# A change to a kernel

A Trainium2 kernel in raw Bass. Each change is traced through the code before it is run; then its result is given, and at the end why.

## The inputs

From the reference program:

~~~python
D_MODEL = 1024
BATCH = 1
SEQ = 256
DEPTH = 1
GRID_W = 64
CTX_LEN = 256
N_HEADS = 4
D_KEY = D_MODEL // 2
D_VAL = D_MODEL
HEAD_K = D_KEY // N_HEADS
HEAD_V = D_VAL // N_HEADS
DECAY_RANK = 16
DECAY_TAU = 16.0
CHUNK = 64
D_CONV = D_MODEL
CONV_W = 3
D_FF = ((-(-8 * D_MODEL // 3)) + 255) // 256 * 256
EPS = 1e-6
IN_SPLITS = (D_KEY, D_KEY, D_VAL, D_VAL, 2 * DECAY_RANK, D_CONV, D_CONV, D_CONV, D_MODEL, D_MODEL)
N_IN = sum(IN_SPLITS)
Q_BLOCK = 128
D_FF_2 = 2816
FFN_RES_WEIGHT = 0.5
ADA_SUBLAYERS = 3
ADA_WIDTH = ADA_SUBLAYERS * 3 * D_MODEL
MLA_HEADS = 8
MLA_Q_RANK = 256
MLA_KV_RANK = 128
MLA_NOPE = 64
MLA_ROPE = 32
MLA_V = 64
ROPE_THETA = 10000.0
CA_HEADS = 8
CA_HEAD_DIM = 64
CA_LEFT_CHUNKS = 8
CA_BAND = CA_LEFT_CHUNKS + 1
MAX_REL_DIST = 256
CA_WIDTH = CA_HEADS * CA_HEAD_DIM
MLA_OUT_WIDTH = MLA_HEADS * MLA_V
W_IN_COLS = MLA_Q_RANK + MLA_KV_RANK + MLA_ROPE + 3 * CA_WIDTH + 2 * D_MODEL
NEG_INF = -1e30
_drawn_inputs = setup_inputs
def setup_inputs(seed=0):
    out = dict(first_inputs(seed))
    for name, value in second_inputs(seed + 1).items():
        if name != "x":
            out[name + "_2"] = value
    return out
def setup_inputs(seed=0):
    import zlib
    import numpy as np
    out = dict(_drawn_inputs(seed))
    spreads = {}
    factors = {'ctx': 2.909,
     'c_ctx': 4.092,
     'b_ada': 4.261,
     'g_mix': 6.292,
     'w_dec_up': 3.168,
     'b_dec': 38.377,
     'g_head': 64.0,
     'g_ffn': 29.118,
     'g_final': 2.794,
     'mla_q_norm_2': 8.0,
     'mla_kv_norm_2': 3.252,
     'rel_bias_2': 4.617,
     'ffn2_norm_2': 3.999}
    for name, (base, spread) in spreads.items():
        noise = np.random.default_rng([zlib.crc32(name.encode()), seed]).standard_normal(out[name].shape)
        drawn = base * np.exp(spread * noise) if base else spread * noise
        out[name] = __import__('jax').numpy.asarray(drawn.astype(out[name].dtype))
    for name, factor in factors.items():
        out[name] = (out[name] * factor).astype(out[name].dtype)
    return out
~~~

## The kernel

This version passes the check below. Parts that the changes do not touch are left out, as marked.

~~~python
import math
from contextlib import ExitStack
import concourse.bass as bass
from concourse import mybir
F32 = mybir.dt.float32
F32R = mybir.dt.float32r
U32 = mybir.dt.uint32
I32 = mybir.dt.int32
ALU = mybir.AluOpType
ACT = mybir.ActivationFunctionType
AX = mybir.AxisListType
P = 128
D = 1024
T = 256
TT = T // P
KD = D // P
EPS = 1e-6
H1, HK, HV = 4, 128, 256
RANK = 16
CH = 64
NC = T // CH
DFF = 2816
NF = DFF // 256
H2 = 8
NOPE, ROPE, VD = 64, 32, 64
HR = ROPE // 2
QH = NOPE + ROPE
NEG = -1e30
QR, KVR = 256, 128
UC = 256
RING = 3
# ... lines 32 to 38 left out
P2 = ([("ql", 0), ("kl", 0), ("cq", 0), ("cq", 1), ("uq", 0), ("ck", 0), ("ck", 1), ("ukv", 0), ("cv", 0), ("cv", 1)]
      + [(s, n) for s in ("ga2", "gb2") for n in range(4)]
      + [("bra", n) for n in range(2)] + [("brb", n) for n in range(2)] + [("out2", n) for n in range(4)])
N1, N2, NFF = len(P1), len(P2), 3 * NF
# ... lines 43 to 49 stand in the diff
TOKEN_MAJOR = ("v", "g", "mix_out", "ql", "kl", "cv", "out2")
# ... lines 51 to 57 stand in the diff
        elif kind in ("bra", "brb"):
            b = [4, 5] if m % 2 == 0 else [6, 7]
# ... lines 60 to 71 left out
    for kind, _ in plan:
        if kind in DVE_EVACS:
# ... lines 74 to 81 left out
JOBS = []
# ... lines 83 to 85 left out
NJ = len(JOBS)
ADA = []
# ... lines 88 to 91 left out
NADA1, NADAF = 20, 10
# ... lines 93 to 95 left out
GATE_UNITS = [0, 20, 24, 36, 48]
NORM_UNITS = {2: (4, 8), 3: (12, 16), 4: (28, 32), 5: (40, 44)}
VEC = {"g_mix": 0, "g_ffn": 8, "ffn1_norm_2": 16, "mix_norm_2": 24, "ffn2_norm_2": 32,
       "b_dec": 40, "w_conv": 48, "mla_q_norm_2": 72, "mla_kv_norm_2": 74}
NVEC = 75
BROWS = 48 + 72
ADA1_STEP = {2 * n + 3: n for n in range(NADA1)}
ADA2_STEP = {2 * n + 1: n for n in range(12)}
def build(nc, a, out, stop=9):
    LIMIT = {1: N1 + 2, 2: N1 + NFF + 2, 3: BASE_P2 + 2, 4: BASE_P2 + N2 + 2}.get(stop, UNITS)
    with ExitStack() as ctx:
        def sb(name, shape, dt=F32):
            return ctx.enter_context(nc.sbuf_tensor(name, shape, dt))
        def sem(name):
            return ctx.enter_context(nc.semaphore(name))
        X = sb("X", [P, TT, D])
        raw = [sb(f"raw{i}", [P, KD * UC]) for i in range(RING)]
        whi = [sb(f"whi{i}", [P, KD * UC], F32R) for i in range(RING)]
        wlo = [sb(f"wlo{i}", [P, KD * UC], F32R) for i in range(RING)]
        ada_raw = sb("ada_raw", [P, KD, UC])
        A_hi = sb("A_hi", [P, KD, T], F32R)
        A_lo = sb("A_lo", [P, KD, T], F32R)
        B_hi = sb("B_hi", [P, KD, T], F32R)
        B_lo = sb("B_lo", [P, KD, T], F32R)
        KB = 256
        arena = sb("arena", [P, 87 * KB])
        ones = sb("ones", [P, P])
        bank = [ctx.enter_context(nc.psum_tensor(f"bank{i}", [P, 512], F32)) for i in range(8)]
# ... lines 124 to 133 left out
        ident = at(85, P)
# ... lines 135 to 142 left out
        vec = cols(80)
        bcol = cols(BROWS)
        c3 = cols(KD, 3)
        shift = cols(2, KD)
        scale = cols(2, KD)
# ... lines 148 to 153 left out
        mhalf = cols(4)
        cos = cols(TT, HR)
        sin = cols(TT, HR)
        acc = at(0, 20 * UC)
        GR = at(20, D)
        ada0 = [at3(8 * j, KD, UC) for j in range(8)]
        ctxX = at3(64, TT, D)
        craw = at3(81, 3, KD)
# ... lines 162 to 168 stand in the diff
        v_c = at3(32, TT, D)
# ... lines 170 to 182 left out
        S = [at3(68, 2, HV), at3(70, 2, HV)]
# ... lines 184 to 198 left out
        sF = at(40, 512)
        hF = at(42, 512)
# ... lines 201 to 214 left out
        U = at(72, 2048)
# ... lines 216 to 234 left out
        hi_ready = sem("hi_ready")
        lo_ready = sem("lo_ready")
        unit_used = sem("unit_used")
# ... lines 238 to 240 left out
        dve_chain = sem("dve_chain")
        pool_chain = sem("pool_chain")
        ada_landed = sem("ada_landed")
        ada_mac = sem("ada_mac")
        start_ada = [sem(f"start_ada{j}") for j in range(8)]
        c_in = sem("c_in")
        c_silu = sem("c_silu")
        vec_in = sem("vec_in")
        x_in = [sem("x_in0"), sem("x_in1")]
        dec_in = sem("dec_in")
        xr_in = sem("xr_in")
# ... lines 252 to 260 stand in the diff
        as_done = sem("as_done")
# ... lines 262 to 266 left out
        xn_done = sem("xn_done")
        tr_done = sem("tr_done")
        h_done = sem("h_done")
        hhi_done = sem("hhi_done")
        hlo_done = sem("hlo_done")
# ... lines 272 to 276 left out
        scan_done = sem("scan_done")
# ... lines 278 to 297 left out
        vlo_done = sem("vlo_done")
# ... lines 299 to 302 left out
        onlo_done = sem("onlo_done")
        mg_done = sem("mg_done")
        mghi_done = sem("mghi_done")
# ... lines 306 to 311 stand in the diff
        lat_n = sem("lat_n")
# ... lines 313 to 325 left out
        jt_sb = sem("jt_sb")
# ... lines 327 to 331 left out
        olo_done = sem("olo_done")
# ... lines 333 to 341 left out
        evac_sem = {"act": act_evac, "dve": dve_evac}
# ... lines 343 to 349 stand in the diff
            w1, w2 = a["w_in"][0], a["w_in_2"][0]
            first = {"dd": (w1, DD0), "k": (w1, K0), "v": (w1, V0), "q": (w1, Q0), "g": (w1, G0), "cb": (w1, CB0),
# ... lines 352 to 374 left out
        def _(sp):
            def load_unit(u, kind, n):
# ... lines 377 to 380 left out
                sp.dma_start(dst, src).then_inc(landed[ring(u)], 16)
            def load_ada(n):
                if n:
                    sp.wait_ge(ada_mac, KD * n)
                sp.dma_start(ada_raw[:], ada_source(n)).then_inc(ada_landed, 16)
            def load_ffn(f):
                w_in, w_out = ffn_w[f]
                u0 = BASE_FFN[f]
# ... lines 389 to 411 stand in the diff
                sp.dma_start(craw[:, s, :], src.rearrange("(p k) -> p k", k=KD)).then_inc(c_in, 16)
            for j in range(8):
                sp.dma_start(ada0[j], a["w_ada"][0].rearrange("(p k) n -> p k n", k=KD)[:, :, UC * j:UC * j + UC])\
                    .then_inc(start_ada[j], 16)
                if j == 3:
                    sp.dma_start(ctxX, a["ctx"].rearrange(tok, p=P)).then_inc(x_in[0], 16)
                    sp.dma_start(X[:], a["x"].rearrange(tok, p=P)).then_inc(x_in[1], 16)
# ... lines 419 to 425 stand in the diff
                if (kind, n) == ("gla_out", 0):
                    sp.wait_ge(on_done, 8)
                    sp.dma_start(Xr, a["x"].rearrange(tok, p=P)).then_inc(xr_in, 16)
            if stop >= 2:
                load_ffn(0)
                sp.wait_ge(x_ready, 2)
                for q, name in enumerate(("g_final", "final_norm_2")):
                    if q == 0:
                        sp.dma_start(finrow[q], a[name].partition_broadcast(P)).then_inc(fin_in, 16)
# ... lines 435 to 456 left out
            for t in range(TT):
                if stop >= 5:
                    sp.wait_ge(out_done, t + 1)
                    sp.dma_start(yv[:, t, :], XN[:, t, :]).then_inc(stored, 16)
                else:
                    sp.wait_ge(x_ready, 2 * stop)
                    sp.dma_start(yv[:, t, :], X[:, t, :]).then_inc(stored, 16)
            sp.wait_ge(stored, 32)
        def norm_source(n):
# ... lines 466 to 471 stand in the diff
            return {6: half, 7: 2 + half, 8: 4 + half, 9: 6 + half}.get(n2)
        def job_slot(n2, half):
# ... lines 474 to 480 left out
        def _(pool):
            n_chain = [0]
            def link(ins):
                n_chain[0] += 1
                ins.then_inc(pool_chain, 1)
                pool.wait_ge(pool_chain, n_chain[0])
# ... lines 487 to 489 left out
            def gate_bias(r):
                blk, c0 = ADA[GATE_UNITS[r]]
                b = a["b_ada"] if blk == 0 else a["b_ada_2"]
                pool.dma_start(GR, b[0, c0:c0 + D].partition_broadcast(P)).then_inc(gr_in, 16)
            def norm(n):
                for t in range(TT):
                    c = 2 * n + t
                    pool.wait_ge(sq_done, c + 1)
                    root(rstd[:, c:c + 1], ss[:, c:c + 1], D).then_inc(rstd_done, 1)
            def full_norm(q):
                for t in range(TT):
# ... lines 501 to 516 stand in the diff
            link(nc.gpsimd.affine_select(out=causal[0][:, CH:P], in_=causal[0][:, CH:P], compare_op=ALU.is_ge,
                                         fill=0.0, base=-CH, pattern=[[0, CH]], channel_multiplier=1))
            link(nc.gpsimd.affine_select(out=causal[1][:, 0:CH], in_=causal[1][:, 0:CH], compare_op=ALU.is_ge,
                                         fill=0.0, base=CH - 1, pattern=[[0, CH]], channel_multiplier=-1))
# ... lines 521 to 528 stand in the diff
                pool.wait_ge(ex_done, g + 1)
                lo, edge = (slice(0, T - 1), slice(T - 1, T)) if d == 0 else (slice(1, T), slice(0, 1))
# ... lines 531 to 569 left out
        def _(act):
            n_chain = [0]
            def link(ins):
                n_chain[0] += 1
                ins.then_inc(act_chain, 1)
                act.wait_ge(act_chain, n_chain[0])
            def run(o, i, f=ACT.Copy, **kw):
                return nc.scalar.activation(o, i, f, **kw)
            def split(u, i=0):
                if isinstance(i, int) and u + 3 * i >= LIMIT:
# ... lines 580 to 586 stand in the diff
                    if n < 2:
# ... lines 588 to 592 left out
                    src = (ctxX if n == 0 else X)[:, t, :]
                    run(junk, src, ACT.Square, accum_out=ss[:, 2 * n + t:2 * n + t + 1]).then_inc(sq_done, 1)
            def modulate(n):
# ... lines 596 to 611 stand in the diff
                b = BANKS1[u]
                act.wait_ge(unit_used, u + 1)
                two = slice(2 * n, 2 * n + 2)
                b3 = [bank[x][:].rearrange("p (m t) -> p m t", m=2) for x in b]
                if kind == "dd":
                    run(ddT[:, 0], b3[0][0:RANK])
                    run(ddT[:, 1], b3[1][0:RANK]).then_inc(act_evac, 1)
# ... lines 619 to 686 left out
            def head_squares():
                act.wait_ge(o_mm, 1)
                for t in range(TT):
# ... lines 690 to 693 left out
                                  accum_out=oss[:, j:j + 1])
# ... lines 695 to 724 stand in the diff
                act.wait_ge(ang_done, 1)
# ... lines 726 to 728 left out
                def evac2(n2):
                    kind, n = P2[n2]
                    b = BANKS2[n2]
                    act.wait_ge(unit_used, BASE_P2 + n2 + 1)
# ... lines 733 to 768 left out
                for n2 in range(N2):
# ... lines 770 to 782 left out
                    for half in range(2):
# ... lines 784 to 789 left out
                        if slot is not None and slot < NJ:
                            j = slot
                            kind, t, heads = JOBS[j]
                            K = P * (t + 1)
# ... lines 794 to 811 left out
            def merge_high(kk, m):
                g = 2 * kk + m
                act.wait_ge(ot_tr, g + 1)
# ... lines 815 to 820 stand in the diff
                src = bass.AP(tensor=v.tensor, offset=0, ap=[[P, n], [1, P]])
                act.dma_start(vrows[r0:r0 + n, :], src).then_inc(vec_in, 16)
# ... lines 823 to 841 stand in the diff
                    evac1(u - 1)
                split(u + 2)
# ... lines 844 to 872 left out
        def _(pe):
            def mm(o, l, r, start, stop, **kw):
                return nc.tensor.matmul(o, l, r, start=start, stop=stop, **kw)
            def three(o, w, x, n, stat_w, first, last, **kw):
                (wh, wl), (xh, xl) = w, x
                for j, (p, q) in enumerate(((wh, xh), (wh, xl), (wl, xh))):
# ... lines 879 to 890 stand in the diff
                        ws = ms if w0 is None else slice(w0, w0 + P)
                        w, xx = (wh[:, k, ws], wl[:, k, ws]), (x[0][:, k, :], x[1][:, k, :])
                    ins = three(o, w, xx, k, not token_major, k == 0, k == KD - 1)
                return ins
# ... lines 895 to 911 stand in the diff
                pe.wait_ge(gr_in, 16 * (r + 1))
# ... lines 913 to 916 left out
                if n is not None:
                    pe.wait_ge(ada_mac, KD * (NORM_UNITS[n][1] + 4))
# ... lines 919 to 927 left out
            def gla(slot):
# ... lines 929 to 934 left out
                q3, k3, qo3 = pair3(q_in), pair3(k_in), pair3(q_out)
                if r == 0:
                    if g == 0:
                        pe.wait_ge(dec_in, 16)
                        pe.wait_ge(act_evac, EV1[6][1])
                    for s in range(2):
                        for h in range(2):
                            c = HK * (2 * p + h)
                            ins = mm(bank[6 + s][:, T * h:T * h + T], wdec[:, d, c:c + HK], ddT[:, 1 - s, d, :],
# ... lines 944 to 983 left out
            def scan_step(g, n):
# ... lines 985 to 994 left out
                if n < 3:
# ... lines 996 to 998 left out
                                 v_l[rows, t, v0:v0 + HV], True, True)
# ... lines 1000 to 1014 stand in the diff
                    for t in range(TT):
                        for x in range(2):
                            for k in range(2):
                                ts, cs = slice(P * t, P * t + P), slice(512 * x, 512 * x + 512)
# ... lines 1019 to 1055 stand in the diff
                        kind, t, heads = JOBS[slot]
                        K = P * (t + 1)
                        if slot:
                            pe.wait_ge(js_sb, slot)
# ... lines 1060 to 1100 left out
                for n2, (kind, n) in enumerate(P2):
                    u = BASE_P2 + n2
                    b = BANKS2[n2]
# ... lines 1104 to 1111 stand in the diff
                        wh = whi[s][:, 0:nk * w].rearrange("p (k w) -> p k w", k=nk)
                        wl = wlo[s][:, 0:nk * w].rearrange("p (k w) -> p k w", k=nk)
                        for t in range(TT):
                            ts = slice(P * t, P * t + P)
                            for x in range(2):
                                cs = slice(x * w // 2, (x + 1) * w // 2)
# ... lines 1118 to 1120 left out
                                                k == 0, k == nk - 1)
# ... lines 1122 to 1135 stand in the diff
                                            (B_hi[:, 4 * kk + k, :], B_lo[:, 4 * kk + k, :]), k, True,
# ... lines 1137 to 1146 stand in the diff
                    if kind == "ukv":
# ... lines 1148 to 1166 left out
            def after_half(n2, half, job, out_group):
# ... lines 1168 to 1184 left out
                slot = job_slot(n2, half)
                if slot is not None:
                    if slot == 0:
                        pe.wait_ge(qk_sb, 8)
                        pe.wait_ge(act_evac, EV2[P2.index(("ukv", 0))][1])
# ... lines 1190 to 1216 stand in the diff
                if kind == "gla_out" and n == 0:
# ... lines 1218 to 1235 stand in the diff
                        ins.then_inc(unit_used, 1)
# ... lines 1237 to 1263 left out
        def _(dve):
            n_chain = [0]
            def link(ins):
                n_chain[0] += 1
                ins.then_inc(dve_chain, 1)
                dve.wait_ge(dve_chain, n_chain[0])
            def tt(o, x, y, op):
                return nc.vector.tensor_tensor(o, x, y, op)
# ... lines 1272 to 1277 left out
            def rest(o, x, hi):
                return tt(o, x, hi.bitcast(F32), ALU.subtract)
# ... lines 1280 to 1293 stand in the diff
                    ins.then_inc(ada_mac, 1)
            def columns(n, b, gain, bias0, src):
                dve.wait_ge(as_mm, max(1, n))
                for s in src:
                    if n < 2:
                        v = bank[b][:, 0:32].rearrange("p (k s) -> p k s", s=2)
                        sh, sc = v[:, 0:KD, s], v[:, KD:2 * KD, s]
                    else:
                        sh, sc = bank[b][:, 0:KD], bank[b][:, KD:2 * KD]
                    tt(shift[:, s, :], sh, bcol[:, bias0:bias0 + KD], ALU.add)
                    link(tt(scale[:, s, :], sc, bcol[:, bias0 + KD:bias0 + 2 * KD], ALU.add))
                    ins = stt(scale[:, s, :], scale[:, s, :], 1.0, vec[:, gain:gain + KD], ALU.add, ALU.mult)
                ins.then_inc(as_done, 1)
# ... lines 1307 to 1312 left out
            def norm(n):
                src, dst = (ctxX if n == 0 else X), norm_source(n)
                for t in range(TT):
                    c = 2 * n + t
                    dve.wait_ge(rstd_done, c + 1)
                    ts(dst[:, t, :], src[:, t, :], rstd[:, c:c + 1], None, ALU.mult).then_inc(xn_done, 1)
# ... lines 1319 to 1324 left out
            def evac1(u):
# ... lines 1326 to 1369 left out
                elif kind == "gla_out":
                    T = (T0, T1)[n % 2]
# ... lines 1372 to 1381 left out
            def residual(u, n, b, count, old):
                T = (T0, T1)[n % 2].rearrange("p (t d) -> p t d", t=TT)
# ... lines 1384 to 1388 left out
                tt(T, bank[b][:].rearrange("p (t d) -> p t d", t=TT), g, ALU.mult).then_inc(dve_evac, 1)
# ... lines 1390 to 1394 left out
            def gla(slot):
                g, r = divmod(slot, 8)
                if g >= 4:
                    return
                d, p, order = gla_pass(g)
                if r == 0:
                    for s, M, E in ((0, k_in, k_ctx), (1, q_out, k_out)):
                        dve.wait_ge(z_abs, 2 * g + s + 1)
                        for h in range(2):
# ... lines 1404 to 1453 left out
            def norm_heads():
                dve.wait_ge(gh_in, 16)
                for t in range(TT):
                    dve.wait_ge(orstd_done, t + 1)
                    for h in range(H1):
                        stt(on[:, t, HV * h:HV * h + HV], bank[2 * t + h // 2][:, HV * (h % 2):HV * (h % 2) + HV],
# ... lines 1460 to 1475 stand in the diff
                        n1 = NADA1 + NADAF * f
# ... lines 1477 to 1503 stand in the diff
                    link(ins)
                    for x in range(2):
                        cs = slice(512 * x, 512 * x + 512)
# ... lines 1507 to 1525 left out
            def second():
# ... lines 1527 to 1624 left out
                for n2 in range(N2):
# ... lines 1626 to 1657 left out
                    if n2 in ADA2_STEP:
                        n = ADA_P2 + ADA2_STEP[n2]
                        p = UC * ada_pos(n)
                        adapt(n, 0, acc[:, p:p + UC], ADA[n][0])
# ... lines 1662 to 1669 stand in the diff
            split(1)
# ... lines 1671 to 1687 left out
            if stop >= 2:
                norm(2)
                norm_low(2)
# ... lines 1691 to 1700 stand in the diff
                norm(5)
                norm_low(5)
                ffn(2)
def turn_parts():
    left, parts = 2 * math.pi, []
    for _ in range(4):
        e = math.floor(math.log2(left))
        step = 2.0 ** (e - 7)
# ... lines 1709 to 1733 left out
~~~

## The check

Each version is built for the chip and then run in the instruction-level simulator with its race detector on. The run must end, and the outputs must be finite and agree with the reference within bounds. A version can fail by a data race, a semaphore race, a deadlock, NaN or inf, wrong values, a read of memory that it has not written, or a refusal by the build. The simulator fills memory that was never written with NaN and refuses most reads of bytes that still belong to an earlier tile.

## Change 1, to the kernel above

~~~diff
--- before.py
+++ after.py
@@ -43,7 +43,6 @@
 BASE_P1 = 0
 BASE_FFN = [N1, N1 + NFF, N1 + 2 * NFF + N2]
 BASE_P2 = N1 + 2 * NFF
-ADA_RUNS = [[(0, 4), (4, 10)], [(0, 10)], [(0, 10)]]
 UNITS = N1 + 3 * NFF + N2
 DUAL = ("dd", "k", "v")
 GLA_U0, GLA_U1 = P1.index(("cb", 0)), P1.index(("conv_out", 3))
@@ -51,7 +50,9 @@
 def unit_banks(base, plan):
     banks, held, before = [], {}, []
     for n, (kind, m) in enumerate(plan):
-        if kind in DUAL:
+        if n == 0:
+            b = [1, 7] if kind == "dd" else [0]
+        elif kind in DUAL:
             b = [4, 5] if n % 2 == 0 else [6, 7]
         elif kind in ("uq", "ukv"):
             b = [0, 1, 2, 3]
@@ -162,7 +163,6 @@
         vrows = at(82, P)
         brows = at(82.5, P)
         c_e = at3(83, 3, KD)
-        arow = ada_raw[0:2, :, :].rearrange("p a b -> p (a b)")
         ddT = arena[0:RANK, 20 * KB:24 * KB].rearrange("p (s d t) -> p s d t", s=2, d=2)
         v_l = at3(24, TT, D)
         on = v_l
@@ -252,9 +252,8 @@
         u_in = sem("u_in")
         pos_in = sem("pos_in")
         gr_in = sem("gr_in")
+        ident_done = sem("ident_done")
         consts = sem("consts")
-        ada0_mm = sem("ada0_mm")
-        ada0_row = sem("ada0_row")
         vec_tr = sem("vec_tr")
         vec_done = sem("vec_done")
         as_mm = sem("as_mm")
@@ -306,6 +305,7 @@
         mglo_done = sem("mglo_done")
         silu_done = sem("silu_done")
         prod_done = sem("prod_done")
+        half_down = sem("half_down")
         fhi_done = sem("fhi_done")
         flo_done = sem("flo_done")
         lat_rs = sem("lat_rs")
@@ -343,7 +343,23 @@
         def ring(u):
             return u % RING
         def landings(u, i=0):
-            return 16 * (u // RING + 1) + 16 * i
+            return lin(16, i, 16 * (u // RING + 1))
+        def lin(a, i, b):
+            if isinstance(i, tuple):
+                return i[0] * (3 * a) + (a * i[1] + b)
+            return a * i + b
+        def feed_forward_steps(eng, f, step):
+            first = 1
+            if f == 0:
+                for i in range(1, 4):
+                    step(i, i)
+                first = 4
+            end = NF - 1 if f < 2 else NF - 4
+            with eng.Fori(0, (end - first) // 3) as j:
+                for m in range(3):
+                    step((j, first + m), first + m)
+            for i in range(end, NF - 1):
+                step(i, i)
         def cview(w, c0, n=UC):
             return w.rearrange("(k p) n -> p k n", p=P)[:, :, c0:c0 + n]
         def unit_source(kind, n):
@@ -389,23 +405,27 @@
                 w_in = w_in.rearrange("(k p) n -> p k n", p=P)
                 w_out = w_out.rearrange("(k p) n -> p k n", p=P)
                 def load(u, i, src, k):
-                    sp.wait_ge(lo_ready, 3 * i + (u - RING + 1))
+                    sp.wait_ge(lo_ready, lin(3, i, u - RING + 1))
                     sp.dma_start(raw[ring(u)][:].rearrange("p (k w) -> p k w", k=k), src)\
                         .then_inc(landed[ring(u)], 16)
+                def piece(a, i, b, n):
+                    if isinstance(i, tuple):
+                        return bass.ds(lin(a, i, b), n)
+                    return slice(a * i + b, a * i + b + n)
+                def step(i, m):
+                    load(u0 + 2, i, w_in[:, :, piece(UC, i, UC, UC)], KD)
+                    load(u0 + 3, i, w_in[:, :, piece(UC, i, DFF + UC, UC)], KD)
+                    load(u0 + 4, i, w_out[:, piece(2, i, 0, 2), :], 2)
+                    if f < 2:
+                        n0 = NADA1 + NADAF * f
+                        blk, c0 = ADA[n0 + m]
+                        w = (a["w_ada"] if blk == 0 else a["w_ada_2"])[0].rearrange("(p k) n -> p k n", k=KD)
+                        sp.wait_ge(ada_mac, lin(KD, i, KD * n0))
+                        sp.dma_start(ada_raw[:], w[:, :, piece(UC, i, c0 - UC * m, UC)]).then_inc(ada_landed, 16)
                 load(u0, 0, w_in[:, :, 0:UC], KD)
                 load(u0 + 1, 0, w_in[:, :, DFF:DFF + UC], KD)
-                for i0, i1 in ADA_RUNS[f]:
-                    with sp.Fori(i0, i1) as i:
-                        load(u0 + 2, i, w_in[:, :, bass.ds(UC * i + UC, UC)], KD)
-                        load(u0 + 3, i, w_in[:, :, bass.ds(UC * i + (DFF + UC), UC)], KD)
-                        load(u0 + 4, i, w_out[:, bass.ds(2 * i, 2), :], 2)
-                        if f < 2:
-                            n0 = NADA1 + NADAF * f
-                            blk, c0 = ADA[n0 + i0]
-                            w = (a["w_ada"] if blk == 0 else a["w_ada_2"])[0].rearrange("(p k) n -> p k n", k=KD)
-                            sp.wait_ge(ada_mac, KD * i + KD * n0)
-                            sp.dma_start(ada_raw[:], w[:, :, bass.ds(UC * i + (c0 - UC * i0), UC)])\
-                                .then_inc(ada_landed, 16)
+                step(0, 0)
+                feed_forward_steps(sp, f, step)
                 load(u0 + 3 * NF - 1, 0, w_out[:, 2 * (NF - 1):2 * NF, :], 2)
             for s, name in enumerate(("c", "c_ctx", "c_2")):
                 src = a[name] if name == "c_ctx" else a[name].rearrange("o n -> (o n)")
@@ -419,7 +439,6 @@
             for u, (kind, n) in enumerate(P1):
                 load_unit(u, kind, n)
                 if u == 3:
-                    sp.wait_ge(as_mm, 1)
                     load_ada(0)
                 if u >= 8 and u % 2 == 0 and (u - 6) // 2 < NADA1:
                     load_ada((u - 6) // 2)
@@ -466,6 +485,8 @@
             return ctxX if n == 0 else X[:] if n == 1 else XN
         def norm_dest(n):
             return (B_hi, B_lo) if n == 0 else (A_hi, A_lo)
+        def norm_bank(n, b):
+            return {0: (0, 1, 2, 3), 1: (4, 5, 6, 0)}.get(n, (4, 5, 6, 7))[b]
         def norm_fp32(n):
             return HF1[n] if n < 2 else HF
         def head_group(n2, half):
@@ -501,16 +522,18 @@
                     c = 12 + 2 * q + t
                     pool.wait_ge(fsq_done, 2 * q + t + 1)
                     root(rstd[:, c:c + 1], ss[:, c:c + 1], D).then_inc(frs_done, 1)
+            nc.gpsimd.memset(mhalf, -0.5)
+            link(nc.gpsimd.memset(ident, 0.0))
+            nc.gpsimd.affine_select(out=ident, in_=ident, compare_op=ALU.not_equal, fill=1.0, base=0,
+                                    pattern=[[-1, P]], channel_multiplier=1).then_inc(ident_done, 1)
+            norm(0)
+            norm(1)
             nc.gpsimd.memset(one, 1.0)
-            nc.gpsimd.memset(mhalf, -0.5)
             nc.gpsimd.memset(ones[:], 1.0)
             nc.gpsimd.memset(ones256, 1.0)
-            nc.gpsimd.memset(ident, 0.0)
             nc.gpsimd.memset(causal[0], 1.0)
             nc.gpsimd.memset(causal[1], 1.0)
             link(nc.gpsimd.memset(msk64, 1.0))
-            link(nc.gpsimd.affine_select(out=ident, in_=ident, compare_op=ALU.not_equal, fill=1.0, base=0,
-                                         pattern=[[-1, P]], channel_multiplier=1))
             for d, sgn in ((0, 1), (1, -1)):
                 link(nc.gpsimd.affine_select(out=causal[d], in_=causal[d], compare_op=ALU.is_ge, fill=0.0, base=0,
                                              pattern=[[sgn, P]], channel_multiplier=-sgn))
@@ -521,8 +544,6 @@
             nc.gpsimd.memset(msk64.rearrange("p (c j) -> p c j", j=CH)[:, :, 0:1], 0.0).then_inc(consts, 1)
             pool.dma_start(ghb, a["g_head"][0].partition_broadcast(P)).then_inc(gh_in, 16)
             pool.dma_start(wdec, a["w_dec_up"][0].rearrange("d r n -> r d n")).then_inc(dec_in, 16)
-            norm(0)
-            norm(1)
             for g in range(4):
                 d, p, order = gla_pass(g)
                 kc3, EX = kTc[:, 2 * p:2 * p + 2, :], pair3(k_ctx)
@@ -580,7 +601,7 @@
                     return
                 act.wait_ge(landed[ring(u)], landings(u, i))
                 if not isinstance(i, int) or u + 3 * i >= RING:
-                    act.wait_ge(unit_used, 3 * i + (u - RING + 1))
+                    act.wait_ge(unit_used, lin(3, i, u - RING + 1))
                 run(whi[ring(u)][:], raw[ring(u)][:]).then_inc(hi_ready, 1)
             def squares(n):
                 for t in range(TT):
@@ -596,16 +617,18 @@
                 s = 1 if n == 0 else 0
                 h, (hi, lo) = norm_fp32(n), norm_dest(n)
                 act.wait_ge(as_done, max(1, n))
-                for b in range(4):
+                for b in range(5):
                     g = 4 * n + b
-                    act.wait_ge(tr_done, g + 1)
-                    for kk in range(2):
-                        k = 2 * b + kk
-                        ins = run(h[:, k, :], bank[4 + b % 2][:, kk * T:kk * T + T], ACT.Identity,
-                                  bias=shift[:, s, k:k + 1], scale=scale[:, s, k:k + 1])
-                    ins.then_inc(h_done, 1)
-                    act.wait_ge(h_done, g + 1)
-                    run(hi[:, 2 * b:2 * b + 2, :], h[:, 2 * b:2 * b + 2, :]).then_inc(hhi_done, 1)
+                    if b < 4:
+                        act.wait_ge(tr_done, g + 1)
+                        for kk in range(2):
+                            k = 2 * b + kk
+                            ins = run(h[:, k, :], bank[norm_bank(n, b)][:, kk * T:kk * T + T], ACT.Identity,
+                                      bias=shift[:, s, k:k + 1], scale=scale[:, s, k:k + 1])
+                        ins.then_inc(h_done, 1)
+                    if b:
+                        act.wait_ge(h_done, g)
+                        run(hi[:, 2 * b - 2:2 * b, :], h[:, 2 * b - 2:2 * b, :]).then_inc(hhi_done, 1)
             def evac1(u):
                 kind, n = P1[u]
                 eng, count = EV1[u]
@@ -695,30 +718,26 @@
                     ins.then_inc(osq_done, 1)
             def ffn(f):
                 u0, n0 = BASE_FFN[f], NF * f
-                def silu(i, u):
-                    act.wait_ge(unit_used, 3 * i + (u + 1))
-                    run(sF, bank[4][:], ACT.Silu).then_inc(silu_done, 1)
+                def silu(i, u, b):
+                    act.wait_ge(unit_used, lin(3, i, u + 1))
+                    run(sF, bank[b][:], ACT.Silu).then_inc(silu_done, 1)
                 def high(i, u):
-                    act.wait_ge(unit_used, 3 * i + u)
-                    act.wait_ge(prod_done, i + (n0 + 1))
+                    act.wait_ge(unit_used, lin(3, i, u))
+                    act.wait_ge(prod_done, lin(1, i, n0 + 1))
                     run(B_hi[:, 0:2, :].rearrange("p a b -> p (a b)"), hF).then_inc(fhi_done, 1)
+                def step(i, m):
+                    silu(i, u0, 4)
+                    high(i, u0 + 2)
+                    for k in range(3):
+                        split(u0 + 4 + k, i)
                 split(u0 + 2)
                 split(u0 + 3)
-                silu(0, u0 + 1)
+                silu(0, u0 + 1, 0)
                 high(0, u0 + 2)
                 for k in range(3):
                     split(u0 + 4 + k)
-                def body(i):
-                    silu(i, u0)
-                    high(i, u0 + 2)
-                    for k in range(3):
-                        split(u0 + 4 + k, i)
-                end = NF - 1 if f < 2 else NF - 2
-                with act.Fori(1, end) as i:
-                    body(i)
-                for i in range(end, NF - 1):
-                    body(i)
-                silu(NF - 1, u0)
+                feed_forward_steps(act, f, step)
+                silu(NF - 1, u0, 4)
                 high(NF - 1, u0 + 2)
                 split(u0 + 3 * NF + 1)
             def second():
@@ -815,6 +834,8 @@
                 k = 4 * kk + 2 * m
                 b = bank[6] if kk == 0 else bank[m]
                 run(B_hi[:, k:k + 2, :], b[:].rearrange("p (m t) -> p m t", m=2)).then_inc(ohi_done, 1)
+            act.wait_ge(c_in, 48)
+            run(c3.rearrange("p k s -> p s k"), craw, ACT.Silu).then_inc(c_silu, 1)
             for name, r0 in VEC.items():
                 v = a[name]
                 n = math.prod(v.shape) // P
@@ -823,19 +844,14 @@
             for name, r0, n in (("b_ada", 0, 48), ("b_ada_2", 48, 72)):
                 src = bass.AP(tensor=a[name].tensor, offset=0, ap=[[P, n], [1, P]])
                 act.dma_start(brows[r0:r0 + n, :], src).then_inc(vec_in, 16)
-            act.wait_ge(c_in, 48)
-            run(c3.rearrange("p k s -> p s k"), craw, ACT.Silu).then_inc(c_silu, 1)
+            act.wait_ge(vec_tr, 1)
+            run(vec[:, 0:NVEC], bank[6][:, 0:NVEC])
+            run(bcol, bank[6][:, P:P + BROWS]).then_inc(vec_done, 1)
             squares(0)
             squares(1)
-            for j, src in ((0, vec[:, 0:NVEC]), (1, bcol)):
-                act.wait_ge(vec_tr, j + 1)
-                run(src, bank[6 + j][:, 0:src.shape[1]]).then_inc(vec_done, 1)
-            for b in range(4):
-                act.wait_ge(ada0_mm, b + 1)
-                run(arow[:, 512 * b:512 * b + 512], bank[b][0:2, :]).then_inc(ada0_row, 1)
-            split(0)
             modulate(0)
             modulate(1)
+            split(0)
             split(1)
             for u in range(N1):
                 if u:
@@ -879,12 +895,14 @@
                     l, r = (p, q) if stat_w else (q, p)
                     ins = mm(o, l, r, first and j == 0, last and j == 2, **kw)
                 return ins
-            def product(u, o, x, half, token_major, w0=0):
+            def product(u, o, x, half, token_major, w0=None, parts=None):
                 s = ring(u)
                 wh = whi[s][:].rearrange("p (k w) -> p k w", k=KD)
                 wl = wlo[s][:].rearrange("p (k w) -> p k w", k=KD)
                 ms = slice(P * half, P * half + P)
                 for k in range(KD):
+                    if parts and k % 2 == 0:
+                        pe.wait_ge(parts[0], parts[1] + k // 2 + 1)
                     if token_major:
                         w, xx = (wh[:, k, :], wl[:, k, :]), (x[0][:, k, ms], x[1][:, k, ms])
                     else:
@@ -895,17 +913,20 @@
             A, B = (A_hi, A_lo), (B_hi, B_lo)
             def norm(n):
                 src = norm_source(n)
-                pe.wait_ge(xn_done, 2 * n + 2)
-                for b in range(4):
-                    g = 4 * n + b
-                    if g >= 2:
-                        pe.wait_ge(h_done, g - 1)
-                    for kk in range(2):
-                        for t in range(TT):
+                for t in range(TT):
+                    pe.wait_ge(xn_done, 2 * n + t + 1)
+                    for b in range(4):
+                        if n == 1 and t == 0 and b == 2:
+                            pe.wait_ge(vec_done, 1)
+                        if n == 1 and t == 0 and b == 3:
+                            pe.wait_ge(h_done, 1)
+                        for kk in range(2):
                             k = 2 * b + kk
                             c = T * kk + P * t
-                            ins = nc.tensor.transpose(bank[4 + b % 2][:, c:c + P], src[:, t, P * k:P * k + P], ident)
-                    ins.then_inc(tr_done, 1)
+                            ins = nc.tensor.transpose(bank[norm_bank(n, b)][:, c:c + P], src[:, t, P * k:P * k + P],
+                                                      ident)
+                        if t == TT - 1:
+                            ins.then_inc(tr_done, 1)
             def gate_and_columns(r, n, b):
                 g0 = GATE_UNITS[r]
                 pe.wait_ge(ada_mac, KD * (g0 + 4))
@@ -1000,15 +1021,15 @@
                     ins.then_inc(kv_mm, 1)
             def ffn(f):
                 u0, n0 = BASE_FFN[f], NF * f
-                Bf = (B_hi, B_lo)
-                def up(u, i, b):
-                    pe.wait_ge(lo_ready, 3 * i + (u + 1))
+                def up(u, i, b, parts=None):
+                    pe.wait_ge(lo_ready, lin(3, i, u + 1))
                     for half in range(2):
-                        ins = product(u, bank[b][:, T * half:T * half + T], A, half, False, None)
+                        ins = product(u, bank[b][:, T * half:T * half + T], A, half, False, None,
+                                      parts if half == 0 else None)
                     ins.then_inc(unit_used, 1)
                 def down(u, i, first, last):
-                    pe.wait_ge(lo_ready, 3 * i + (u + 1))
-                    pe.wait_ge(flo_done, i + (n0 + 1))
+                    pe.wait_ge(lo_ready, lin(3, i, u + 1))
+                    pe.wait_ge(flo_done, lin(1, i, n0 + 1))
                     s = ring(u)
                     wh = whi[s][:].rearrange("p (k w) -> p k w", k=2)
                     wl = wlo[s][:].rearrange("p (k w) -> p k w", k=2)
@@ -1019,37 +1040,24 @@
                                 ins = three(bank[2 * t + x][:], (wh[:, k, cs], wl[:, k, cs]),
                                             (B_hi[:, k, ts], B_lo[:, k, ts]), k, False,
                                             first and k == 0, last and k == 1, skip_group_check=True)
+                        if last and t == 0:
+                            ins.then_inc(half_down, 1)
                     ins.then_inc(unit_used, 1)
-                pe.wait_ge(hlo_done, 4 * (2 + f + (f == 2)) + 4)
-                up(u0, 0, 4)
-                up(u0 + 1, 0, 5)
-                pe.wait_ge(prod_done, n0 + 1)
-                up(u0 + 2, 0, 4)
-                up(u0 + 3, 0, 5)
-                down(u0 + 4, 0, True, False)
-                with pe.Fori(1, NF - 1) as i:
-                    pe.wait_ge(prod_done, i + (n0 + 1))
+                def step(i, m):
+                    pe.wait_ge(prod_done, lin(1, i, n0 + 1))
                     up(u0 + 2, i, 4)
                     up(u0 + 3, i, 5)
                     down(u0 + 4, i, False, False)
+                up(u0, 0, 0, (hlo_done, 4 * (2 + f + (f == 2))))
+                up(u0 + 1, 0, 1)
+                up(u0 + 2, 0, 4)
+                up(u0 + 3, 0, 5)
+                pe.wait_ge(prod_done, n0 + 1)
+                down(u0 + 4, 0, True, False)
+                feed_forward_steps(pe, f, step)
                 pe.wait_ge(prod_done, n0 + NF)
                 gate_and_columns((1, 2, 4)[f], (3, 4, None)[f], 4)
-                last_down(u0, n0)
-            def last_down(u0, n0):
-                u = u0 + 3 * NF - 1
-                pe.wait_ge(lo_ready, u + 1)
-                pe.wait_ge(flo_done, n0 + NF)
-                s = ring(u)
-                wh = whi[s][:].rearrange("p (k w) -> p k w", k=2)
-                wl = wlo[s][:].rearrange("p (k w) -> p k w", k=2)
-                for t in range(TT):
-                    for x in range(2):
-                        for k in range(2):
-                            ts, cs = slice(P * t, P * t + P), slice(512 * x, 512 * x + 512)
-                            ins = three(bank[2 * t + x][:], (wh[:, k, cs], wl[:, k, cs]),
-                                        (B_hi[:, k, ts], B_lo[:, k, ts]), k, False, False, k == 1,
-                                        skip_group_check=True)
-                ins.then_inc(unit_used, 1)
+                down(u0 + 2, NF - 1, False, True)
             def second():
                 def job(slot):
                     if slot < NJ:
@@ -1104,8 +1112,6 @@
                     s = ring(u)
                     pe.wait_ge(lo_ready, u + 1)
                     wait_banks(n2, BEFORE2[n2], EV2)
-                    if n2 == 0:
-                        pe.wait_ge(hlo_done, 4 * 4 + 4)
                     if kind in ("uq", "ukv"):
                         k0, nk, w = (0, 2, 768) if kind == "uq" else (2, 1, 1024)
                         pe.wait_ge(lat_lo, 1)
@@ -1122,14 +1128,14 @@
                         ins.then_inc(unit_used, 1)
                     elif kind in ("bra", "brb"):
                         kk = kind == "brb"
-                        if n == 0:
-                            pe.wait_ge(olo_done, 4 if kk else 2)
-                            if not kk:
-                                pe.wait_ge(jt_sb, NJ)
+                        if n == 0 and not kk:
+                            pe.wait_ge(jt_sb, NJ)
                         wh = whi[s][:].rearrange("p (k w) -> p k w", k=4)
                         wl = wlo[s][:].rearrange("p (k w) -> p k w", k=4)
                         for m in range(4):
                             for k in range(4):
+                                if m == 0 and n == 0 and k % 2 == 0:
+                                    pe.wait_ge(olo_done, 2 * kk + k // 2 + 1)
                                 cs = slice(P * m, P * m + P)
                                 ins = three(bank[b[m // 2]][:, T * (m % 2):T * (m % 2) + T],
                                             (wh[:, k, cs], wl[:, k, cs]),
@@ -1137,10 +1143,11 @@
                                             k == 0, k == 3)
                         ins.then_inc(unit_used, 1)
                     else:
-                        if kind == "out2" and n == 0:
-                            pe.wait_ge(mglo_done, 8)
                         for half in range(2):
-                            ins = product(u, bank[b[0]][:, T * half:T * half + T], A, half, kind in TOKEN_MAJOR, None)
+                            first = {"ql": (hlo_done, 4 * 4), "out2": (mglo_done, 4)}
+                            parts = first.get(kind) if n == 0 and half == 0 else None
+                            ins = product(u, bank[b[0]][:, T * half:T * half + T], A, half, kind in TOKEN_MAJOR, None,
+                                          parts)
                             if half:
                                 ins.then_inc(unit_used, 1)
                             after_half(n2, half, job, out_group)
@@ -1190,27 +1197,20 @@
                     job(slot)
                     if slot in (13, 14):
                         out_group(0, slot - 13)
+            pe.wait_ge(ident_done, 1)
+            pe.wait_ge(vec_in, 16 * (len(VEC) + 2))
+            nc.tensor.transpose(bank[6][:, 0:NVEC], vrows[0:NVEC, :], ident[0:NVEC, 0:NVEC])
+            nc.tensor.transpose(bank[6][:, P:P + BROWS], brows[0:BROWS, :], ident[0:BROWS, 0:BROWS]).then_inc(vec_tr, 1)
             pe.wait_ge(c_silu, 1)
             for j in range(8):
                 if j == 4:
-                    pe.wait_ge(consts, 1)
-                    pe.wait_ge(vec_in, 16 * (len(VEC) + 2))
-                    nc.tensor.transpose(bank[6][:, 0:NVEC], vrows[0:NVEC, :], ident[0:NVEC, 0:NVEC])\
-                        .then_inc(vec_tr, 1)
-                    nc.tensor.transpose(bank[7][:, 0:BROWS], brows[0:BROWS, :], ident[0:BROWS, 0:BROWS])\
-                        .then_inc(vec_tr, 1)
+                    norm(0)
                 pe.wait_ge(start_ada[j], 16)
-                for k in range(KD):
-                    ins = mm(bank[j // 2][0:2, UC * (j % 2):UC * (j % 2) + UC], c3[:, k, 0:2], ada0[j][:, k, :],
-                             k == 0, k == KD - 1)
-                if j % 2:
-                    ins.then_inc(ada0_mm, 1)
-            pe.wait_ge(ada0_row, 4)
-            pe.wait_ge(vec_done, 2)
-            for k in range(16):
-                ins = nc.tensor.transpose(bank[6][:, 2 * k:2 * k + 2], arow[:, P * k:P * k + P], ident[0:2, 0:2])
+                for m in range(2 * j, 2 * j + 2):
+                    for k in range(KD):
+                        ins = mm(bank[7][:, 2 * m:2 * m + 2], ada0[j][:, k, P * (m % 2):P * (m % 2) + P],
+                                 c3[:, k, 0:2], k == 0, k == KD - 1)
             ins.then_inc(as_mm, 1)
-            norm(0)
             norm(1)
             for u, (kind, n) in enumerate(P1):
                 b = BANKS1[u]
@@ -1218,18 +1218,19 @@
                     gate_and_columns(0, 2, 3)
                 pe.wait_ge(lo_ready, u + 1)
                 wait_banks(u, BEFORE1[u], EV1)
-                if u == 0:
-                    pe.wait_ge(hlo_done, 8)
-                if kind == "conv_out":
-                    pe.wait_ge(vlo_done, 4)
-                if kind == "gla_out":
-                    pe.wait_ge(onlo_done, 4)
-                if kind == "mix_out":
-                    pe.wait_ge(mglo_done, 4)
                 x = B if kind in ("conv_out", "gla_out") else A
+                if kind == "dd":
+                    for x, low in ((1, 0), (0, 4)):
+                        for half in range(2):
+                            ins = product(u, bank[b[x]][:, T * half:T * half + T], (A, B)[x], half, False, RANK * half,
+                                          (hlo_done, low))
+                    ins.then_inc(unit_used, 1)
+                    continue
                 for half in range(2):
-                    w0 = RANK * half if kind == "dd" else None
-                    ins = product(u, bank[b[0]][:, T * half:T * half + T], x, half, kind in TOKEN_MAJOR, w0)
+                    w0 = None
+                    first = {"conv_out": (vlo_done, 0), "gla_out": (onlo_done, 0), "mix_out": (mglo_done, 0)}
+                    parts = first.get(kind) if n == 0 and half == 0 else None
+                    ins = product(u, bank[b[0]][:, T * half:T * half + T], x, half, kind in TOKEN_MAJOR, w0, parts)
                     if kind in DUAL:
                         ins = product(u, bank[b[1]][:, T * half:T * half + T], B, half, kind in TOKEN_MAJOR, w0)
                     if half:
@@ -1280,14 +1281,14 @@
             def split(u, i=0):
                 if isinstance(i, int) and u + 3 * i >= LIMIT:
                     return
-                dve.wait_ge(hi_ready, 3 * i + (u + 1))
+                dve.wait_ge(hi_ready, lin(3, i, u + 1))
                 rest(wlo[ring(u)][:], raw[ring(u)][:], whi[ring(u)][:]).then_inc(lo_ready, 1)
             def adapt(n, i, dst, blk):
                 s = 0 if blk == 0 else 2
-                dve.wait_ge(ada_landed, 16 * i + 16 * (n + 1))
+                dve.wait_ge(ada_landed, lin(16, i, 16 * (n + 1)))
                 for k in range(KD):
                     if k:
-                        dve.wait_ge(ada_mac, KD * i + (KD * n + k))
+                        dve.wait_ge(ada_mac, lin(KD, i, KD * n + k))
                         ins = stt(dst, ada_raw[:, k, :], c3[:, k, s:s + 1], dst, ALU.mult, ALU.add)
                     else:
                         ins = ts(dst, ada_raw[:, k, :], c3[:, k, s:s + 1], None, ALU.mult)
@@ -1460,16 +1461,16 @@
                             orstd[:, 4 * t + h:4 * t + h + 1], ghb, ALU.mult, ALU.mult).then_inc(on_done, 1)
             def ffn(f):
                 u0, n0 = BASE_FFN[f], NF * f
-                def hidden(i):
-                    dve.wait_ge(silu_done, i + (n0 + 1))
-                    if not isinstance(i, int) or i + n0:
-                        dve.wait_ge(flo_done, i + n0)
-                    tt(hF, sF, bank[5][:], ALU.mult).then_inc(prod_done, 1)
-                    dve.wait_ge(fhi_done, i + (n0 + 1))
+                def hidden(i, b):
+                    dve.wait_ge(silu_done, lin(1, i, n0 + 1))
+                    if i != 0 or n0:
+                        dve.wait_ge(flo_done, lin(1, i, n0))
+                    tt(hF, sF, bank[b][:], ALU.mult).then_inc(prod_done, 1)
+                    dve.wait_ge(fhi_done, lin(1, i, n0 + 1))
                     rest(B_lo[:, 0:2, :].rearrange("p a b -> p (a b)"), hF,
                          B_hi[:, 0:2, :].rearrange("p a b -> p (a b)")).then_inc(flo_done, 1)
-                def body(i, i0):
-                    hidden(i)
+                def step(i, m):
+                    hidden(i, 5 if m else 1)
                     split(u0 + 4, i)
                     split(u0 + 5, i)
                     if f < 2:
@@ -1477,27 +1478,25 @@
                         if isinstance(i, int):
                             dst = acc[:, UC * (NADAF * f + i):UC * (NADAF * f + i) + UC]
                         else:
-                            dst = acc[:, bass.ds(UC * i + UC * NADAF * f, UC)]
-                        adapt(n1, i, dst, ADA[n1 + i0][0])
+                            dst = acc[:, bass.ds(lin(UC, i, UC * NADAF * f), UC)]
+                        adapt(n1, i, dst, ADA[n1 + m][0])
                     split(u0 + 6, i)
                 split(u0 + 2)
                 split(u0 + 3)
-                body(0, 0)
-                for i0, i1 in (((1, 4), (4, NF - 1)), ((1, NF - 1),), ((1, NF - 2),))[f]:
-                    with dve.Fori(i0, i1) as i:
-                        body(i, i0)
-                if f == 2:
-                    body(NF - 2, 0)
-                hidden(NF - 1)
-                split(u0 + 3 * NF + 1)
+                step(0, 0)
+                feed_forward_steps(dve, f, step)
+                hidden(NF - 1, 5)
                 r, n, q = ((1, 3, 0), (2, 4, None), (4, None, 1))[f]
                 gate_row(r)
                 if n is not None:
                     gain = VEC[{3: "ffn1_norm_2", 4: "mix_norm_2"}[n]]
                     columns(n, 4, gain, bias_col(n), (0,))
                 dve.wait_ge(gr_done, r + 1)
-                dve.wait_ge(unit_used, u0 + 3 * NF)
                 for t in range(TT):
+                    if t == 0:
+                        dve.wait_ge(half_down, f + 1)
+                    else:
+                        dve.wait_ge(unit_used, u0 + 3 * NF)
                     for x in range(2):
                         cs = slice(512 * x, 512 * x + 512)
                         ins = stt(yF[2 * t + x], bank[2 * t + x][:], 0.5 if f else 1.0, GR[:, cs], ALU.mult, ALU.mult)
@@ -1662,8 +1661,8 @@
                 evac2(N2 - 1)
             norm(0)
             norm(1)
-            dve.wait_ge(vec_done, 2)
-            columns(0, 6, VEC["g_mix"], 0, (0, 1))
+            dve.wait_ge(vec_done, 1)
+            columns(0, 7, VEC["g_mix"], 0, (0, 1))
             split(0)
             norm_low(0)
             norm_low(1)
@@ -1691,10 +1690,12 @@
                 ffn(0)
             if stop >= 3:
                 norm(3)
+                split(BASE_FFN[1] + 1)
                 norm_low(3)
                 ffn(1)
             if stop >= 4:
                 norm(4)
+                split(BASE_P2 + 1)
                 norm_low(4)
                 second()
             if stop >= 5:
~~~

### Trace

1. Hunks in order.
- ADA_RUNS goes. `unit_banks` gives unit 0 `[1, 7]` (dd) or `[0]` (ql).
- `arow` goes, the view of `ada_raw`. `ident_done` and `half_down` arrive; `ada0_mm` and `ada0_row` go.
- `lin` and `feed_forward_steps` replace the Fori runs with bodies of three, on SP, ACT, PE and DVE.
- SP: `load_ada(0)` loses its `as_mm` wait.
- `norm_bank`: norm 0 in banks 0-3, norm 1 in 4, 5, 6, 0, the others in 4-7.
- Pool: `mhalf`, `ident` and two norms come before the other constants.
- ACT: modulate is pipelined by one; c3 first; vec and bcol from bank 6; split(0) moves.
- PE: `parts` waits by pairs of k; first ffn ups in banks 0 and 1; `half_down`; ada columns straight into bank 7; the dd loop; waits split for olo, mglo, vlo, onlo, hlo.
- DVE: `hidden(i, b)`; the next block's second split moves behind `norm(3)` and `norm(4)`.

2. Trips of `feed_forward_steps`, NF = 11. f=0: 1, 2, 3, then first 4, end 10, two loop trips: 4..9. f=1: first 1, three trips: 1..9. f=2: end 7, two trips 1..6, then 7, 8, 9. Each covers 1..9, with 0 outside. For `(j, q)`, `lin(a, i, b)` is 3aj + aq + b, that is a(3j+q)+b. Units advance three per step, so `ring(u)` is constant under RING = 3. The ada slice is 3·UC·j + c0 of ADA[n0+m], never negative; f=0 jumps from 24 to 27, inside the old contiguous run 4..10. In f=2, int 9 calls `split(u0 + 6, 9)`, u0+33 = UNITS, which returns. `i != 0` with a tuple is true, as needed.

3. Does startup hang? Pool needs sq_done for norm(0). ACT reaches `squares(0)` after `vec_tr`; PE gives that after `ident_done` and vec_in 16·11. `ident_done` precedes Pool's norms, and ACT's silu and DMAs precede the wait. PE then needs c_silu, given first. At j=4 `norm(0)` needs xn_done from DVE, which needs rstd from Pool. `as_mm` comes before PE's `norm(1)`, whose b=3 waits `h_done` 1. ACT gives that in modulate(0) after `as_done`; DVE gives as_done from as_mm and vec_done. DVE's split(0) waits ACT's split(0), which follows modulate(1); modulate needs no lo value. No cycle.

4. Are the ada columns right? Tile j has 256 columns, m = 2j, 2j+1; the output is `bank[7][:, 2m:2m+2]`, [128, 2], K summed over 8. `columns(0, 7, ...)` reads 32 columns as (k s), shift k 0..7, scale 8..15. Each accumulation group ends before the next begins; the Trainium skill's PSUM page says the first matmul clears only bits of the bank, so finished columns keep their data.

5. Startup banks. Bank 6 holds vec at 0:75 and bcol at 128:248; norm(1) b=2 waits `vec_done`, which follows both ACT reads. Bank 0 is rewritten in b=3 after h_done 1, so norm 0's first pair has been read. dd writes bank 7 first, after hlo_done 1, which follows DVE's `columns`; bank 1 afterwards, after hlo_done 5, so norm 0 is wholly read. `(A, B)[x]` with `b[x]` keeps A in b[0], and norm 0's destination is B with counts 1..4. `evac1` takes its banks from BANKS1.

6. The removed `arow`: `load_ada(0)` fills `ada_raw`, now with no other reader at start. DVE's adapt writes `acc` over ada0 only after `columns`, which waited `as_mm`. Closed.

7. The removed `pe.wait_ge(consts, 1)` also carried ACT and DVE. Who still orders `one`, `ones`, the masks? PE waits `dec_in` before the first decay matmul, and Pool issues that DMA after the linked waits over those memsets. `gr_in` comes later on Pool too. The final memset of msk64 is not linked; its readers are in lines left out. mhalf is written before the linked ident memset, ahead of `root`.

8. Norms 2 to 5 use four banks, written at t=0 and t=1; tr_done comes in the t=1 pass. PE now starts at xn_done 2n+1. Could an old reader of 4-7 remain? The residual reads and `columns` are on DVE ahead of its norm, and a gate row is waited by `gr_done`. The pipelined modulate waits h_done g for pair b-1; b=4 gives 4n+4. Counts agree.

9. First ffn trip. up(u0) in bank 0 waits hlo_done 9, 10, 11, 12 for f=0; up(u0+1) goes to bank 1; units u0+2, u0+3 go to 4 and 5 after all hlo, so every norm bank is read. silu(0) waits unit_used u0+2 and reads 0; hidden(0,1) reads 1. PE waits prod_done n0+1 before down writes banks 0-3. Step 1 overwrites 4, 5 only after prod_done n0+2. silu(1) waits u0+4 units, exactly those issued. `high(i)` waits u0+3i+2, which includes the preceding down. Old contents of bank 0 were read before x_ready and hence before hlo.

10. Last trip: `down(u0 + 2, NF - 1, False, True)` is unit u0+32, lo_ready u0+33, flo_done n0+11. half_down fires after t=0, banks 0 and 1 complete; DVE reads those while PE writes 2 and 3, different banks. The Trainium skill's PSUM page makes different banks safe. DVE waits unit_used u0+33 for t=1. The places of yF are left out.

11. The moved split: unit u0+34 is split after `norm(3)`. Does anything needed before that wait for it? SP's load of unit u0'+2 needs lo_ready u0', given in step 9 of the loop; ACT's high copy precedes `squares`. The order of lo_ready stays u0', u0'+1, u0'+2. No hang, and `BASE_P2 + 1` is the same.

12. Partial waits elsewhere. bra: olo_done 1, 2; brb: 3, 4, at m=0, covering B chunks 4kk+k. bra n=0 is in banks 4 and 5, while ACT's merge reads 6 for kk=0 and 0, 1 for kk=1; no shared bank. out2: mglo 5..8; mix_out 1..4; ql: hlo 17..20 in bank 0, away from 4-7. conv_out and gla_out: do their banks coincide with banks still read for the later pairs? Those bank choices and the order of vlo and onlo are left out; `wait_banks` covers evacuations only. That remains the open point.

13. Weighing: trips, counts, startup order and printed bank hand-overs agree. The riskiest new access is PE's norm(1) transpose into bank 0 while norm 0 drains, closed by `pe.wait_ge(h_done, 1)`. What remains is unseen: msk64 and the gla_out banks, either of which would be a race. The forecast is a pass.

Verdict before the run: it passes the check (chance of passing: 77 in 100).

### Result

The version failed with a data race.

~~~text
RaceCondition: Single-core race (core 0)
READ(arena) without proper synchronization with prior op WRITE(arena) which is Pool instruction #27, but this READ is only synchronized with Pool instructions through #26.
Prior Instruction I-722 :  PL Memset wait:S[pool_chain]>=10 out=[dt.float32@arena_set+18432:[[22272, 128], [64, 8]]] mode=Const constant=0  update:S[consts]++1
Current Instruction I-9685 : DVE TensorScalarPtr wait:S[dve_chain]>=4 out=[dt.float32@arena_set+13312:[[22272, 128], [1, 512]]] in=[dt.float32@arena_set+18432:[[22272, 128], [1, 512]], 0, dt.float32@arena_set+15872:[[22272, 128], [1, 512]]] op0=AluOpType.mult reverse0=False op1=AluOpType.add reverse1=False apply_transpose=False is_tensor_scalar_addr=False is_scalar_tensor_tensor=True is_tensor_tensor_scan=True negate_second_output=False  update:S[scan_done]++1
~~~

## Trying a fix

Step 7 left this open. Pool #27 is the `msk64` memset carrying `consts`; DVE's scan I-9685 reads offset 18432, covered only through #26. Removing PE's `consts` wait lost that edge. Restoring it before the P1 unit loop orders all later consumers while keeping the early startup.

~~~diff
--- before.py
+++ after.py
@@ -1213,4 +1213,5 @@
             ins.then_inc(as_mm, 1)
             norm(1)
+            pe.wait_ge(consts, 1)
             for u, (kind, n) in enumerate(P1):
                 b = BANKS1[u]
~~~

PE passes `consts` before its first unit, and the scan follows PE's decay matmuls through `z_abs`, so the memset is ordered before it. Before the memset Pool waits only for `sq_done` and its own chain; ACT issues the squares after `vec_tr`, which PE gave earlier, so no cycle arises. The risk is a second fault hidden by the first: the partial waits of conv_out and gla_out against banks in lines left out. A pass is still more likely. Chance of passing: 77 in 100.

The patched version passed the check.

The run confirms that the wait closes the reported race and that no hang or second race follows in the simulator; the patched version was not run on a chip. The patch cures the fault, with the route from PE through `z_abs` to the scan resting on left-out lines. It gives up PE starting its first units before Pool's constants are complete; a wait beside `pe.wait_ge(dec_in, 16)` would be a later place to mend, but readers of the constants in left-out lines could come before it.

## Why change 1 failed

The rule deciding the case comes from the message: a read must be synchronised with the prior write. The Trainium skill's GPSIMD page agrees that completion gates only what waits on the instruction's semaphore.

Before the change, `pe.wait_ge(consts, 1)` stood ahead of the vec transposes. From there the order reached ACT through `vec_tr` and DVE through `vec_done`. Whether the memset could really still be running at the scan on a chip is not settled.

The trace in hindsight. Step 7 reached the place and let it go, and step 13 still forecast a pass. The assumption left unchecked was that some other edge covered the last memset.

The printed code pointed the other way: the memset's only signal is `.then_inc(consts, 1)`, and the diff deletes the only printed wait on `consts`. The `dec_in` edge examined in step 7 covers only the constants up to the last linked instruction. Issuing the DMA after the memset does not show the memset complete. The norms' `rstd_done` increments, formerly behind the memset, now come ahead of it.

Step 13 named a second open point, the `gla_out` banks. The patched version leaves those lines as they are, and it passed the check. The other counts, such as hlo_done 9 to 12 in step 9 and unit u0+34 in step 11, hold.

To carry over. When a change removes a wait on a semaphore, find the writes whose completion only that semaphore reports and look for another wait that covers each. For the race detector, a later DMA issued from the same Pool queue does not cover a memset that no Pool wait or explicit drain has covered before it.
